# A change to a kernel

A Trainium2 kernel in Tile for eight cores. Each change is traced through the code before it is run; then its result is given, and at the end why.

## The inputs

From the reference program:

~~~python
D_MODEL = 1024
BATCH = 1
SEQ = 256
DEPTH = 2
N_META = 16
A_HEAD_DIM = 64
A_W = D_MODEL // 2
A_HEADS = A_W // A_HEAD_DIM
IDX_HEADS = 8
IDX_DIM = 64
TOPK_MAX = 256
B_HEAD_DIM = 64
B_HALF = B_HEAD_DIM // 2
B_W = D_MODEL // 4
B_HEADS = B_W // B_HEAD_DIM
C_HEAD_DIM = 64
C_W = D_MODEL // 4
C_HEADS = C_W // C_HEAD_DIM
RET_CHUNK = 128
ROPE_BASE = 10000.0
REL_BUCKETS = 32
REL_MAX_DIST = 128
D_FF = 4 * D_MODEL
Q_BLOCK = 128
EPS = 1e-6
IN_SIZES = (A_W, A_W, A_W, IDX_HEADS * IDX_DIM, IDX_DIM, IDX_HEADS, B_W, B_W, B_W, C_W, C_W, C_W, C_W)
IN_COLS = sum(IN_SIZES)
kernel_name = 'hybrid_dsa_diff_retention_block'
_first_inputs = setup_float32
_narrow_inputs = setup_float32
_drawn_inputs = setup_float32
def setup_float32(seed: int = 0) -> dict:
    key = jax.random.key(0)
    ks = jax.random.split(key, 16)
    def nrm(k, shape, scale):
        return jax.random.normal(k, shape, jnp.float32) * scale
    return {
        'x': nrm(ks[0], (BATCH, SEQ, D_MODEL), 1.0),
        'meta': nrm(ks[1], (N_META, D_MODEL), 1.0),
        'rel_bias': nrm(ks[2], (REL_BUCKETS, A_HEADS + B_HEADS), 0.5),
        'w_in': nrm(ks[3], (DEPTH, D_MODEL, IN_COLS), D_MODEL ** -0.5),
        'norm_mix': 1.0 + nrm(ks[4], (DEPTH, D_MODEL), 0.01),
        'diff_lambda': nrm(ks[5], (DEPTH, 4, B_HALF), 0.1),
        'diff_norm': 1.0 + nrm(ks[6], (DEPTH, B_HEAD_DIM), 0.01),
        'ret_norm': 1.0 + nrm(ks[7], (DEPTH, C_W), 0.01),
        'w_out': nrm(ks[8], (DEPTH, D_MODEL, D_MODEL), 0.5 * D_MODEL ** -0.5),
        'norm_ff': 1.0 + nrm(ks[9], (DEPTH, D_MODEL), 0.01),
        'w_ff1': nrm(ks[10], (DEPTH, D_MODEL, D_FF), D_MODEL ** -0.5),
        'w_ff2': nrm(ks[11], (DEPTH, D_FF, D_MODEL), 0.5 * D_FF ** -0.5),
        'final_norm': 1.0 + nrm(ks[12], (D_MODEL,), 0.01),
    }
def setup_float32(seed=0):
    import zlib
    import numpy as np
    out = dict(_first_inputs(seed))
    spreads = {}
    factors = {'norm_mix': 4.444,
     'diff_norm': 8.0,
     'ret_norm': 8.0,
     'norm_ff': 6.019,
     'final_norm': 5.776}
    for name, (base, spread) in spreads.items():
        noise = np.random.default_rng([zlib.crc32(name.encode()), seed]).standard_normal(out[name].shape)
        drawn = base * np.exp(spread * noise) if base else spread * noise
        out[name] = jnp.asarray(drawn.astype(out[name].dtype))
    for name, factor in factors.items():
        out[name] = (out[name] * factor).astype(out[name].dtype)
    return out
def setup_float32(seed=0):
    out = dict(_narrow_inputs(seed))
    wider = {'diff_norm': 11.67, 'ret_norm': 4.11, 'norm_ff': 3.48, 'final_norm': 6.5}
    for name, times in wider.items():
        mean = out[name].mean()
        out[name] = (mean + times * (out[name] - mean)).astype(out[name].dtype)
    return out
def setup_float32(seed=0):
    import zlib
    import numpy as np
    out = dict(_drawn_inputs(seed))
    spreads = {}
    factors = {}
    for name, (base, spread) in spreads.items():
        noise = np.random.default_rng([zlib.crc32(name.encode()), seed]).standard_normal(out[name].shape)
        drawn = base * np.exp(spread * noise) if base else spread * noise
        out[name] = jnp.asarray(drawn.astype(out[name].dtype))
    for name, factor in factors.items():
        out[name] = (out[name] * factor).astype(out[name].dtype)
    return out
def setup_inputs():
    return {k: jnp.asarray(v).astype(jnp.bfloat16) for k, v in setup_float32(0).items()}
~~~

## The kernel

This version passes the check below. Parts that the changes do not touch are left out, as marked.

~~~python
import math
import ml_dtypes
import numpy as np
import concourse.bass as bass
from concourse import mybir
BF = mybir.dt.bfloat16
F32 = mybir.dt.float32
AF = mybir.ActivationFunctionType
OP = mybir.AluOpType
AX = mybir.AxisListType
NPBF = ml_dtypes.bfloat16
T = 272
D = 1024
NQ = 34
NR = 32
L = 544
OFF = 271
NEG = -30000.0
BIGNEG = -1.0e30
TAKEN = -3.0e30
def input_shard_spec():
    c8 = ("core_a", "core_b", "hbm")
    return {
        "x": (None, c8, None),
        "meta": (c8, None),
        "w_ff1": (None, None, c8),
        "w_ff2": (None, c8, None),
    }
def _bucket(n):
    n = np.maximum(n, 0)
    nf = np.maximum(n, 1).astype(np.float32)
    large = 16 + (np.log(nf / np.float32(16)) / np.float32(math.log(128 / 16)) * np.float32(16)).astype(np.int32)
    large = np.minimum(large, 31)
    return np.where(n < 16, n, large)
# ... lines 35 to 75 left out
    at = 0
    def add(name, a):
        nonlocal at
        full = np.zeros((128, a.shape[1]), np.float32)
        full[:a.shape[0]] = a
        cols[name] = (at, a.shape[1])
        at += a.shape[1]
        parts.append(full)
# ... lines 84 to 136 left out
    def addf(name, a):
        nonlocal fat
        full = np.zeros((128, a.shape[1]), np.float32)
        full[:a.shape[0]] = a
        fcols[name] = (fat, a.shape[1])
        fat += a.shape[1]
        fparts.append(full)
# ... lines 144 to 167 left out
    def __init__(self, tc, eng):
        self.tc, self.eng = tc, eng
    def __getattr__(self, name):
        call = getattr(self.eng, name)
        def issue(*args, **kw):
            return self.tc.keep_in_program_order(call(*args, **kw))
        return issue
def kernel(tc, ins, outs):
# ... lines 176 to 178 left out
    pe, ve, ac, po, sp_ = (InOrder(tc, e) for e in (nc.tensor, nc.vector, nc.scalar, nc.gpsimd, nc.sync))
# ... lines 180 to 187 left out
    NC = t_core.shape[2]
# ... lines 189 to 191 left out
    with (
# ... lines 193 to 197 left out
        tc.tile_pool(name="dr", bufs=1, space=bass.MemoryType.DRAM) as dp,
    ):
        def ps(shape, dt=F32, tag="ps"):
            return pp.tile(shape, dt, name=tag, tag=tag, bufs={"ps": 4, "o": 2, "s": 2}[tag])
        def wk(name, shape, dt=F32):
            return kp.tile(shape, dt, name=name, tag=name)
        fz = cp.tile([128, 512], BF, name="fz")
        ve.memset(fz[:], 1.0)
        def fill(count, cols=512):
            t = ps([128, 512])
            for _ in range(count):
                pe.matmul(t[:, 0:cols], lhsT=fz[:, 0:128], rhs=fz[:, 0:cols], start=True, stop=True)
        ac.preload_act_table_set("natural_log_exp_and_others")
        xin = cp.tile([34, D], BF, name="xin")
        sp_.dma_start(out=xin[0:32, :], in_=ins["x"][0, :, :])
        sp_.dma_start(out=xin[32:34, :], in_=ins["meta"][:, :])
        cb = cp.tile([128, t_bf.shape[1]], BF, name="cb")
        ac.dma_start(out=cb[:, 0:256], in_=d_bf[:, 0:256])
        grow = cp.tile([48, 128], BF, name="grow")
        eps = cp.tile([128, 1], F32, name="eps")
        ve.memset(eps[:], 1e-6)
        ve.memset(grow[:], 0.0)
        grow_m = cp.tile([16, 128], BF, name="grow_m")
        ac.dma_start(out=grow_m[:], in_=ins["norm_mix"][:, :].rearrange("l (k p) -> (l k) p", p=128))
        caus = cp.tile([32, T], BF, name="caus")
        cf = cp.tile([128, t_f.shape[1]], F32, name="cf")
        t33s = cp.tile([32, 12], BF, name="t33s")
        dl = cp.tile([128, 256], BF, name="dl")
        e2 = cp.tile([8, 256], F32, name="e2")
        qsc = cp.tile([128, 2], F32, name="qsc")
        oh = cp.tile([33, L], BF, name="oh")
        po.dma_start(out=t33s[:], in_=ins["rel_bias"][:, :])
        po.dma_start(out=oh[:], in_=d_oh[:, :])
        po.dma_start(out=cf[:], in_=d_f[:, :])
        po.dma_start(out=dl[:], in_=ins["diff_lambda"][:, :, :].rearrange("a b c -> (a b c)").partition_broadcast(128))
        po.dma_start(out=grow[16:32, :], in_=ins["norm_ff"][:, :].rearrange("l (k p) -> (l k) p", p=128))
        def load_grow():
            for e in range(2):
                po.dma_start(out=grow[40:42, 64 * e:64 * e + 64], in_=ins["diff_norm"][:, :])
            po.dma_start(out=grow[42:46, :], in_=ins["ret_norm"][:, :].rearrange("l (k p) -> (l k) p", p=128))
            po.dma_start(out=grow[32:40, :], in_=ins["final_norm"][:].rearrange("(k p) -> k p", p=128))
        def load_small1():
            sp_.dma_start(out=caus[:], in_=d_caus[bass.ds(pid, 1), :, :].rearrange("o p f -> (o p) f"))
            sp_.dma_start(out=qsc[:], in_=d_qs[bass.ds(pid, 1), :, :].rearrange("o p f -> (o p) f"))
        def load_small2(g):
            ve.tensor_copy(cb[0:1, 256:257], g[:, 0, :])
            sp_.dma_start(out=cb[:, 256:], in_=d_bf[:, 256:])
        def B(name, rows=128):
            a, n = bcols[name]
            return cb[0:rows, a:a + n]
        def Fc(name, rows=128):
            a, n = fcols[name]
            return cf[0:rows, a:a + n]
        ident = B("ident")
        tcore = cp.tile([128, NC], BF, name="tcore_sb")
# ... lines 253 to 256 left out
        win = ins["w_in"]
        def chunked(t, src, K, step, gate=None):
            v = src.rearrange("(k p) c -> p k c", p=128)
            if gate is not None:
                ve.tensor_copy(t[0:1, 0:K:step, 0:1], gate.to_broadcast([1, K // step, 1]))
            for a in range(0, K, step):
                sp_.dma_start(out=t[:, a:a + step, :], in_=v[:, a:a + step, :])
        def wtile(name, cols, tag=None, K=8):
            return wp.tile([128, K, cols], BF, name=name, tag=tag or name)
        def wload(name, src, cols, step, gate=None, tag=None):
            t = wtile(name, cols, tag)
            chunked(t, src, 8, step, gate)
            return t
        def load_a(l, w, gate=None):
            t = wtile("wki%d" % l, 136)
            if gate is not None:
                ve.tensor_copy(t[0:1, 0:1, 64:65], gate)
            sp_.dma_start(out=t[:, :, 64:136], in_=win[l, :, 2048:2120].rearrange("(k p) c -> p k c", p=128))
            w["ki"] = t
        def load_k(l, w, gate=None):
            w["k"] = wload("wk%d" % l, win[l, :, bass.ds(koff, 128)], 128, 8, gate)
        def load_qi(l, w, ks, gate=None):
            if "qi" not in w:
                w["qi"] = wtile("wqi%d" % l, 512)
            v = win[l, :, 1536:2048].rearrange("(k p) c -> p k c", p=128)
            if gate is not None:
                ve.tensor_copy(w["qi"][0:1, 0:8:4, 0:1], gate.to_broadcast([1, 2, 1]))
            for a in ks:
                sp_.dma_start(out=w["qi"][:, a:a + 4, :], in_=v[:, a:a + 4, :])
        def load_q(l, w, gate=None):
            w["q"] = wload("wq%d" % l, win[l, :, bass.ds(qoff, 128)], 128, 8, gate)
        def load_core(gate):
            ve.tensor_copy(tcore[0:1, 0:1], gate[:, 0, :])
            sp_.dma_start(out=tcore[:], in_=d_core[bass.ds(pid, 1), :, :].rearrange("o p f -> (o p) f"))
        def load_v(l, w, gate=None):
            w["v"] = wload("wv%d" % l, win[l, :, bass.ds(voff, 128)], 128, 8, gate)
        def load_gc(l, w, gate=None):
            w["gc"] = wload("wgc%d" % l, win[l, :, 3656:3912], 256, 4, gate)
        def load_o(l, w, gate=None):
            w["o"] = wload("wo%d" % l, ins["w_out"][l, :, :], 1024, 1, gate, tag="wo")
        def load_f1(l, w, gate=None):
            w["f1"] = wload("wf1%d" % l, ins["w_ff1"][l, :, :], 512, 2, gate, tag="wf1")
        def load_f2(l, w, gate=None):
            t = wtile("wf2%d" % l, 1024, "wf2", 4)
            chunked(t, ins["w_ff2"][l, :, :], 4, 1, gate)
            w["f2"] = t
        W = [{}, {}]
# ... lines 304 to 307 left out
        lprod = cp.tile([128, 4, 32], F32, name="lprod")
        lsum = cp.tile([128, 4], F32, name="lsum")
        lexp = cp.tile([128, 4], F32, name="lexp")
        cvec = cp.tile([128, 2], F32, name="cvec")
        cvecm = cp.tile([48, 2], F32, name="cvecm")
        lam = cp.tile([128, 2], F32, name="lam")
        lam_init = [0.8 - 0.6 * math.exp(-0.3 * l) for l in range(2)]
        t33 = cp.tile([33, 16], BF, name="t33")
        rv_sb = cp.tile([16, L], BF, name="rv_sb")
        rv = dp.tile([16, L], BF, name="rv")
        rvt = rv[:, :]
        bias = [cp.tile([128, T], BF, name="bias%d" % t) for t in range(4)]
        biasm = cp.tile([48, T], BF, name="biasm")
        Ps = {}
        for nm_, rows_ in (("b0", 128), ("b1", 128), ("a0", 128), ("a1", 128), ("m", 48)):
            Ps[nm_] = cp.tile([rows_, 384], BF, name="P" + nm_)
            ve.memset(Ps[nm_][:, T:384], 0.0)
        qbA = cp.tile([128, 2, 384], BF, name="qbA")
        qbB = cp.tile([128, 2, 4, 32], BF, name="qbB")
        qbC = cp.tile([128, 2, 2, 32], BF, name="qbC")
        qm = cp.tile([128, 6, 48], BF, name="qm")
        qmf = qm[:].rearrange("p f c -> p (f c)")
        qmC = cp.tile([128, 2, 2, 2], BF, name="qmC")
        for t in (qbA, qbB, qbC, qm, qmC, biasm):
            ve.memset(t[:], 0.0)
        X = []
        for l in range(2):
            n = NQ if l == 0 else NR
            e = {}
            e["ki"] = xp.tile([128, 8, 2, NQ], BF, name="ki_all%d" % l)
            e["u"] = xp.tile([128, 8, NQ, 8], BF, name="u_all%d" % l)
            e["q"] = xp.tile([128, 8, n], BF, name="q_all%d" % l)
            e["K"] = xp.tile([128, 8, 384], BF, name="K_all%d" % l)
            ve.memset(e["K"][:, 6:8, T:384], 0.0)
            e["V"] = xp.tile([128, 8, 2, 128], BF, name="V_all%d" % l)
            e["Vm"] = xp.tile([128, 8, 128], BF, name="Vm_all%d" % l)
            for j in range(2):
                ac.activation(e["Vm"][:, 4 * j:4 * j + 4, :].rearrange("p f c -> p (f c)"), fz[:], AF.Copy, scale=0.0)
            for j in range(2):
                e["u2%d" % j] = xp.tile([128, 8, 4, n], BF, name="u2%d_all%d" % (j, l))
            for j in range(4):
                e["r%d" % j] = xp.tile([128, 8, 2, n], BF, name="r%d_%d" % (j, l))
            X.append(e)
        fin_all = xp.tile([128, 8, 256], BF, name="fin_all")
        shared = [t[:] for e in X for t in e.values()] + [fin_all[:]]
        gains_m = cp.tile([128, 16], F32, name="gains_m")
        gains = cp.tile([128, 48], F32, name="gains")
        Gs = [cp.tile([128, 4, NQ if l == 0 else NR], F32, name="G%d" % l) for l in range(2)]
        gd = cp.tile([128, 2], F32, name="gd")
        c80 = cp.tile([128, 1], F32, name="c80")
        ve.memset(c80[:], 80.0)
        ve.memset(t33[:], NEG)
        for l in range(2):
            ve.memset(Gs[l][:, 0:2, :], 0.0)
        h = wk("h0", [128, 8, NQ])
        fill(5)
        tp = ps([128, 8, NQ], BF)
        for k in range(8):
# ... lines 366 to 369 left out
        ve.tensor_copy(gains_m[:], gpm[:])
        fill(2)
        small = []
        def setup_gains():
            gp = ps([128, 48], BF)
            pe.transpose(gp[:], grow[:], ident[0:48, 0:48])
            ac.copy(gains[:], gp[:])
            for l in range(2):
                small.append(lambda l=l: ve.tensor_scalar(gd[:, l:l + 1], gains[:, 40 + l:41 + l], 1.0 - lam_init[l], None, OP.mult))
                small.append(lambda l=l: ve.tensor_scalar(Gs[l][:, 0:2, :], Gs[l][:, 0:2, :], gd[:, l:l + 1], None, OP.add))
        def setup_lam():
            dlv = dl[:].rearrange("p (a b c) -> p a b c", b=2, c=32)
            ve.tensor_mul(lprod[:], dlv[:, :, 0, :], dlv[:, :, 1, :])
            ve.tensor_reduce(lsum[:], lprod[:], axis=AX.X, op=OP.add)
        def setup_lam2():
            ac.activation(lexp[:], lsum[:], AF.Exp)
            small.append(lambda: ve.tensor_sub(lam[:], lexp[:, 1:4:2], lexp[:, 0:4:2]))
            for l in range(2):
                small.append(lambda l=l: ve.tensor_scalar(lam[:, l:l + 1], lam[:, l:l + 1], -lam_init[l], None, OP.add))
            for l in range(2):
                small.append(lambda l=l: ve.scalar_tensor_tensor(cvec[:, l:l + 1], Fc("cm")[:, 1:2], lam[:, l:l + 1], Fc("cm")[:, 0:1], OP.mult, OP.add))
                small.append(lambda l=l: ve.scalar_tensor_tensor(cvecm[:, l:l + 1], Fc("cmm", 48)[:, 1:2], lam[0:48, l:l + 1], Fc("cmm", 48)[:, 0:1], OP.mult, OP.add))
        def setup_rv():
            for a, n in ((0, 512), (512, 32)):
                rp = ps([16, n], tag="s")
                pe.matmul(rp[:], lhsT=t33[:], rhs=oh[:, a:a + n], start=True, stop=True)
                ac.copy(rv_sb[:, a:a + n], rp[:])
        def store_rv():
            sp_.dma_start(out=rv[:, :], in_=rv_sb[:])
        def load_bias(ts):
            for t in ts:
                src = bass.AP(tensor=rvt.tensor, offset=rvt.offset + 4 * t * L + 224 - pid * 32, ap=[[L, 4], [1, 32], [1, T]])
                sp_.dma_start(out=bias[t][:], in_=src)
        def load_biasm():
            for b in range(2):
                src = bass.AP(tensor=rvt.tensor, offset=rvt.offset + 8 * b * L + 270 - pid * 2, ap=[[L, 8], [1, 2], [1, T]])
                sp_.dma_start(out=biasm[32 * b:32 * b + 16, :], in_=src)
        def sumsq(sp, sq, k0, k1):
            for k in range(k0, k1):
                pe.matmul(sp[:], lhsT=B("ones"), rhs=sq[:, k, :], start=k == 0, stop=k == 7)
        def rstd(sp, n, power):
            ln = wk("lnv", [128, n])
            ac.activation(ln[:], sp[:], AF.Ln, bias=eps[:], scale=1.0 / D)
            r = wk("rstd", [128, n])
            ac.activation(r[:], ln[:], AF.Exp, scale=power)
            return r
        with tc.collective(replica_groups=[list(range(8))], shared_outs=shared, sems=28) as cc:
            sems = list(cc.sems)
            def gather(dst, src, pat):
                s = sems.pop(0)
                inc = cc.remote_dma_broadcast_einops(dst, src, remote_sem=s, repeat=pat)
                cc.wait_inc(s, inc, acquire=[dst])
            def a2a(dst, src, pat):
                s = sems.pop(0)
                inc = cc.remote_dma_broadcast_einops(dst, src, remote_sem=s, rearrange=pat)
                cc.wait_inc(s, inc, acquire=[dst])
            def front(l):
                n = NQ
                f = {"hg": wk("hg", [128, 8, n]), "hi": wk("hi", [128, 8, n], BF), "lo": wk("lo", [128, 8, n], BF),
                     "sq": wk("sq", [128, 8, n], BF), "sp": ps([128, n]), "kip": ps([128, n], tag="o")}
                return f
            def front_piece(l, f, h, k0, k1):
                w = W[l]
                s = slice(k0, k1)
                ac.activation(f["sq"][:, s, :], h[:, s, :], AF.Square)
                ve.tensor_mul(f["hg"][:, s, :], h[:, s, :], gains_m[:, 8 * l + k0:8 * l + k1].unsqueeze(2).to_broadcast([128, k1 - k0, NQ]))
                ve.tensor_copy(f["hi"][:, s, :], f["hg"][:, s, :])
                ve.tensor_sub(f["lo"][:, s, :], f["hg"][:, s, :], f["hi"][:, s, :])
            def front_mm(l, f, k0, k1):
                w = W[l]
                sumsq(f["sp"], f["sq"], k0, k1)
                for us in ("hi", "lo"):
                    for k in range(k0, k1):
                        pe.matmul(f["kip"][:], lhsT=w["ki"][:, k, 0:128], rhs=f[us][:, k, :],
                                  start=k == 0 and us == "hi", stop=k == 7 and us == "lo")
            def proj_wi(f, w, ks, uss=("hi", "lo")):
                if "wip" not in f:
                    f["wip"] = ps([8, NR])
                for us in uss:
                    for k in ks:
                        pe.matmul(f["wip"][:], lhsT=w["ki"][:, k, 128:136], rhs=f[us][:, k, 0:NR], start=k == 0 and us == "hi", stop=k == 7 and us == "lo")
            def proj_qi(f, w, ks, uss=("hi", "lo")):
                if "qip" not in f:
                    f["qip"] = ps([128, 4, NR], tag="o")
                for k in ks:
                    for us in uss:
                        for m in range(4):
                            pe.matmul(f["qip"][:, m, :], lhsT=w["qi"][:, k, 128 * m:128 * m + 128], rhs=f[us][:, k, 0:NR],
                                      start=k == 0 and m == 0 and us == "hi", stop=k == 7 and m == 3 and us == "lo")
            def make_wsel(wis):
                wsel = []
                for t in range(2):
                    wbp = ps([128, NR])
                    pe.matmul(wbp[:], lhsT=e2[:, 128 * t:128 * t + 128], rhs=wis[:], start=True, stop=True)
                    ws = wk("wsel%d" % t, [128, NR])
                    ve.tensor_mul(ws[:], wbp[:], Fc("delta"))
                    wsel.append(ws)
                return wsel
            def caus_bias():
                t = ps([32, T], tag="o")
                pe.matmul(t[:], lhsT=ident[0:32, 0:32], rhs=caus[:], start=True, stop=False)
                return t
            F = front(0)
            for l in range(2):
                w, x = W[l], X[l]
                n = NQ if l == 0 else NR
                metas = l == 0
                if l == 0:
                    po.tensor_copy(w["ki"][:, :, 0:64], w["ki"][:, :, 64:128])
                    load_grow()
                    front_piece(0, F, h, 0, 8)
# ... lines 481 to 489 left out
                gather(x["ki"][:].rearrange("p r a q -> p r (a q)"), khl[:].rearrange("p a q -> p (a q)"), "R p f -> S p R f")
                uht = wk("uh", [128, NQ, 8], BF)
                uh = uht[:].rearrange("p q k -> p k q")
                ve.tensor_mul(uh, F["hg"][:], r[:].unsqueeze(1).to_broadcast([128, 8, NQ]))
                gather(x["u"][:].rearrange("p r a q -> p r (a q)"), uht[:].rearrange("p a q -> p (a q)"), "R p f -> S p R f")
                g = khl[0:1, 0:1, 0:1]
                gu = uht[0:1, 0:1, 0:1]
                if l == 0:
                    load_k(0, w, gu)
                    load_small2(gu)
                else:
                    load_v(1, w, gu)
                    load_gc(1, w, gu)
                if l == 0:
# ... lines 504 to 514 left out
                    load_bias((0, 1))
                    fill(1)
                    proj_qi(F, w, range(4, 8))
                    wsel = make_wsel(wis)
                else:
                    proj_wi(F, w, range(6), ("lo",))
                    proj_wi(F, w, range(6, 8))
# ... lines 522 to 526 left out
                    proj_qi(F, w, range(6, 8))
                    fill(1)
                qip = F["qip"]
                qhi = wk("qhi", [128, 4, NR], BF)
                ac.copy(qhi[:], qip[:])
                qlo = wk("qlo", [128, 4, NR], BF)
                ve.tensor_sub(qlo[:], qip[:], qhi[:])
# ... lines 534 to 546 left out
                for t in range(2):
                    rr = wk("relu%d" % t, [128, T])
                    if t == 0:
                        ac.activation(rr[:], dpss[t][:], AF.Relu)
                    else:
                        ve.tensor_scalar(rr[:], dpss[t][:], 0.0, None, OP.max)
                    rel.append(rr)
                fill(2)
                for t in range(2):
                    pe.matmul(sps[:], lhsT=wsel[t][:], rhs=rel[t][:], start=False, stop=t == 1)
# ... lines 557 to 561 left out
                def tmax(r):
                    ve.max(top8[:, r, :], (sps if r == 0 else wrk)[:])
                    if small:
                        small.pop(0)()
                def trep(r):
                    ve.match_replace(wrk[:], top8[:, r, :], (sps if r == 0 else wrk)[:], TAKEN)
                    if small:
                        small.pop(0)()
                tmax(0)
                trep(0)
# ... lines 572 to 574 left out
                ksb = wk("ksb", [128, T], BF)
                ac.copy(ksb[:], kps[:])
                kt1 = wk("kt1", [128, T])
                po.tensor_mul(kt1[:], ksb[:], cosk)
                kpp = ps([128, T], tag="s")
                pe.matmul(kpp[:], lhsT=B("perm"), rhs=ksb[:], start=True, stop=True)
# ... lines 581 to 583 left out
                    tmax(2)
                    trep(2)
                kt2 = wk("kt2", [128, T])
                ve.tensor_mul(kt2[:], kpp[:], sink)
                kr = wk("kr", [128, T], BF)
                ve.tensor_add(kr[:], kt1[:], kt2[:])
                if l == 0:
                    load_gc(0, w, kr[0:1, 0:1].unsqueeze(1))
                qps = ps([128, 8, n], tag="s")
                for k in range(8):
                    pe.matmul(qps[:], lhsT=w["q"][:, k, :], rhs=x["u"][:, :, 0:n, k], start=k == 0, stop=k == 7)
                qsb = wk("qsb", [128, 8, n], BF)
                ac.activation(qsb[:], qps[:], AF.Copy, scale=qsc[:, 0:1])
                xq = x["q"]
                a2a(xq[:], qsb[:], "R p S f -> S p R f")
                gather(x["K"][:, :, 0:T], kr[:], "R p f -> S p R f")
                vmp = ps([16, 128])
                for k in range(8):
                    pe.matmul(vmp[:], lhsT=uf[:, 256:T, k], rhs=w["v"][:, k, :], start=k == 0, stop=k == 7)
                vms = wk("vms", [16, 128], BF)
                ac.copy(vms[:], vmp[:])
                gather(x["Vm"][0:16], vms[:], "R p f -> S p R f")
                vps = ps([128, 2, 128])
                for j in range(2):
                    for k in range(8):
                        pe.matmul(vps[:, j, :], lhsT=uf[:, 128 * j:128 * j + 128, k], rhs=w["v"][:, k, :],
                                  start=k == 0 and j == 0, stop=k == 7 and j == 1)
                vsb = wk("vsb", [128, 2, 128], BF)
                ac.copy(vsb[:], vps[:])
                gather(x["V"][:].rearrange("p r j c -> p r (j c)"), vsb[:].rearrange("p j c -> p (j c)"), "R p f -> S p R f")
                fill(3)
                for m in range(4):
                    po.tensor_copy(qbB[32 * m:32 * m + 32, :, m, :], xq[32 * m:32 * m + 32, 4:6, 0:NR])
                qcs = xq[:, 6:8, :]
                qt1 = wk("qt1", [128, 2, n])
                po.tensor_mul(qt1[:], qcs, cosq[:, 0:n].unsqueeze(1).to_broadcast([128, 2, n]))
                qpp = ps([128, 2, n])
                pe.matmul(qpp[:], lhsT=B("perm"), rhs=qcs, start=True, stop=True)
                for e in range(2):
                    a, b = 64 * e, 64 * e + 64
                    ac.copy(qbA[a:b, :, :].rearrange("p a (g y) -> p a g y", y=192)[:, :, :, 32 * e:32 * e + 32],
                            xq[a:b, 0:4, 0:NR].rearrange("p (a g) q -> p a g q", g=2))
                if metas:
                    for m in range(4):
                        ac.copy(qmf[32 * m:32 * m + 32, 176:288].rearrange("p (t y) -> p t y", y=56)[:, :, 48 + 2 * m:50 + 2 * m],
                                xq[32 * m:32 * m + 32, 4:6, NR:NQ])
                    for e in range(2):
                        a, b = 64 * e, 64 * e + 64
                        ac.copy(qmf[a:b, 0:208].rearrange("p (f y) -> p f y", y=52)[:, :, 2 * e:2 * e + 2], xq[a:b, 0:4, NR:NQ])
                K, V, Vm = x["K"], x["V"], x["Vm"]
                kts = ((0, 128, 128), (128, 256, 128), (256, 272, 16))
                def inject(dst, lhsT, src, stop=False, start=True):
                    dv = dst.rearrange("p (r q) -> p r q", q=NQ)
                    pe.matmul(dv[:, :, 0:NR], lhsT=lhsT, rhs=src[:, 16:T], start=start, stop=False)
                    pe.matmul(dv[:, :, NR:NQ], lhsT=lhsT, rhs=src[:, 0:16], start=False, stop=stop)
                def rowmax(sp_, rows, tag):
                    nm = wk("nm" + tag, [rows, 1])
                    ve.tensor_reduce(nm[:], sp_, axis=AX.X, op=OP.max, negate=True)
                    return nm
                def expo(sp_, nm, rows, tag):
                    P = Ps[tag]
                    sm = wk("sm" + tag, [rows, 1])
                    ac.activation(P[:, 0:T], sp_, AF.Exp, bias=nm[:], accum_out=sm[:])
                    return P, sm
                def recip(sm, rows, tag):
                    rs = wk("rs" + tag, [rows, 1])
                    ve.reciprocal(rs[:], sm[:])
                    return rs
                def trans(P, dg, cols):
                    tps = ps([128, 3, cols])
                    for kt, (a, b, kn) in enumerate(kts):
                        pe.matmul(tps[:, kt, :], lhsT=P[:, a:a + 128], rhs=dg, start=True, stop=True)
                    return tps
                both = ((slice(0, 128), slice(0, 2)), (slice(0, 16), slice(2, 3)))
                pta = [wk("pta%d%d" % (t, l), [128, 3, 4, n], BF) for t in range(2)]
                ptb = [wk("ptb%d%d" % (t, l), [128, 3, 2, n], BF) for t in range(2)]
                ptc = wk("ptc%d" % l, [128, 3, 4, n], BF)
                def pv(Ot, j, pt, c):
                    for kt in range(3):
                        f = pt_f[j]
                        lh = V[:, f, kt, :] if kt < 2 else Vm[:, f, :]
                        pe.matmul(Ot[:, f % 4, :], lhsT=lh, rhs=pt[:, kt, 2 * c:2 * c + 2, :].rearrange("p x q -> p (x q)"), start=kt == 0, stop=kt == 2)
                pt_f = list(range(8))
                sbs = [ps([128, T]) for _ in range(2)]
                for t in range(2):
                    inject(sbs[t][:], B("anti"), bias[2 + t])
                def rounds(a, b):
                    for r in range(a, b):
                        tmax(r)
                        trep(r)
                rounds(3 if l == 0 else 2, 5)
                tmax(5)
                qt2 = wk("qt2", [128, 2, n])
                ve.tensor_mul(qt2[:], qpp[:], sinq[:, 0:n].unsqueeze(1).to_broadcast([128, 2, n]))
                trep(5)
                for e in range(2):
                    a, b = 64 * e, 64 * e + 64
                    po.tensor_add(qbC[a:b, :, e, :], qt1[a:b, :, 0:NR], qt2[a:b, :, 0:NR])
                if metas:
                    for e in range(2):
                        a, b = 64 * e, 64 * e + 64
                        po.tensor_add(qmC[a:b, :, e, :], qt1[a:b, :, NR:NQ], qt2[a:b, :, NR:NQ])
                for t in range(2):
                    pe.matmul(sbs[t][:], lhsT=qbB[:, t, :, :].rearrange("p m q -> p (m q)"), rhs=K[:, 4 + t, 0:T], start=False, stop=True)
                if metas:
                    sm_ = ps([48, T])
                    inject(sm_[:], B("antim", 48), biasm)
                sas = [ps([128, T], tag="s") for _ in range(2)]
                for t in range(2):
                    inject(sas[t][:], B("anti"), bias[t])
                for t in range(2):
                    for g in range(2):
                        pe.matmul(sas[t][:], lhsT=qbA[:, t, 128 * g:128 * g + 128], rhs=K[:, 2 * t + g, 0:T], start=False, stop=False)
                cps = ps([128, 3, 136])
                for kt, (a, b, kn) in enumerate(kts):
                    for f in range(2):
                        pe.matmul(cps[:, kt, 64 * f:64 * f + 64], lhsT=K[:, 6 + f, a:a + 128],
                                  rhs=qbC[:, f, :, :].rearrange("p e q -> p (e q)"), start=True, stop=True)
                    if metas:
                        for f in range(2):
                            pe.matmul(cps[:, kt, 128 + 4 * f:132 + 4 * f], lhsT=K[:, 6 + f, a:a + 128],
                                      rhs=qmC[:, f, :, :].rearrange("p e q -> p (e q)"), start=True, stop=True)
                if metas:
                    for f in range(6):
                        pe.matmul(sm_[:], lhsT=qm[:, f, :], rhs=K[:, f, 0:T], start=False, stop=f == 5)
                gps = ps([128, 2, n], tag="o")
                for m in range(2):
                    for k in range(8):
                        pe.matmul(gps[:, m, :], lhsT=w["gc"][:, k, 128 * m:128 * m + 128], rhs=uh[:, k, 0:n],
                                  start=k == 0 and m == 0, stop=k == 7 and m == 1)
                fill(1 if l == 0 else 2)
                dtv = DT.rearrange("p (k x q) -> p k x q", k=3, x=4)
                dtm = DTm.rearrange("p (k x q) -> p k x q", k=3, x=4)
                def mulc():
                    ve.tensor_mul(ptc[:, :, :, 0:NR], cps[:, :, 0:128].rearrange("p k (x q) -> p k x q", x=4), dtv[:, :, :, :])
                    if metas:
                        ve.tensor_mul(ptc[:, :, :, NR:NQ], cps[:, :, 128:136].rearrange("p k (x q) -> p k x q", x=4), dtm[:, :, :, :])
                def diagb(t):
                    rs = recip(pb[t][1], 128, "b%d" % t)
                    dg = wk("dgb%d" % t, [128, 64], BF)
                    po.tensor_scalar(dg[:], B("selb"), rs[:], cvec[:, l:l + 1], OP.mult, OP.mult)
                    return dg
                def diaga(t):
                    rs = recip(pa[t][1], 128, "a%d" % t)
                    dg = wk("dga%d" % t, [128, 128], BF)
                    ve.tensor_scalar(dg[:], ident, rs[:], None, OP.mult)
                    return dg
                def copyb(t):
                    ac.copy(ptb[t][:, :, :, 0:NR], tpb[t][:].rearrange("p k (x q) -> p k x q", x=2))
                def copya(t):
                    v = tpa[t][:].rearrange("p k (x q) -> p k x q", x=4)
                    if t == 1:
                        ac.copy(pta[t][:, :, :, 0:NR], v)
                    else:
                        ve.tensor_copy(pta[t][:, :, :, 0:NR], v)
                g = vsb[0:1, 0:1, 0:1]
                load_o(l, w, g)
                load_f1(l, w, g)
                tmax(6)
                nmb = [rowmax(sbs[0][:], 128, "b0")]
                trep(6)
                nmb.append(rowmax(sbs[1][:], 128, "b1"))
                pb = [expo(sbs[t][:], nmb[t], 128, "b%d" % t) for t in range(2)]
                tmax(7)
                dgb = [diagb(0)]
                tpb = [trans(pb[0][0], dgb[0][:], 64)]
                fill(1)
                copyb(0)
                trep(7)
                dgb.append(diagb(1))
                msk = wk("msk", [32, T], BF)
                ve.tensor_scalar(msk[:], wrk[:], -2.0e30, NEG, OP.is_gt, OP.mult)
                for t in range(2):
                    inject(sas[t][:], B("dup", 32), msk, stop=True, start=False)
                if metas:
                    nmm = rowmax(sm_[:], 48, "m")
                nma = [rowmax(sas[0][:], 128, "a0")]
                nma.append(rowmax(sas[1][:], 128, "a1"))
                mulc()
                tpb.append(trans(pb[1][0], dgb[1][:], 64))
                copyb(1)
                gt = wk("gt", [128, 2, n])
                ac.activation(gt[:], gps[:], AF.Relu, bias=c80[:])
                G = Gs[l]
                for f in range(2):
                    ac.activation(G[:, 2 + f, :], gps[:, f, :], AF.Copy, scale=gains[:, 42 + 2 * l + f:43 + 2 * l + f])
                ac.activation(gt[:], gt[:], AF.Exp, scale=-1.0, bias=c80[:])
                ac.activation(gt[:], gt[:], AF.Ln, bias=1.0)
                ac.activation(gt[:], gt[:], AF.Exp, scale=-1.0)
                po.tensor_mul(G[:, 2:4, :], G[:, 2:4, :], gt[:])
                if metas:
                    Pm, smm = expo(sm_[:], nmm, 48, "m")
                pa = [expo(sas[t][:], nma[t], 128, "a%d" % t) for t in range(2)]
                OB = ps([128, 4, 2 * n], tag="o")
                OA = ps([128, 4, 2 * n], tag="o")
                dga = [diaga(0)]
                if metas:
                    rsm = recip(smm, 48, "m")
                    dgm = wk("dgm", [48, 24], BF)
                    po.tensor_scalar(dgm[:], B("selm", 48), rsm[:], cvecm[:, l:l + 1], OP.mult, OP.mult)
                dga.append(diaga(1))
                if not metas:
                    for t in range(2):
                        pv(OB, 4 + t, ptb[t], 0)
                for f in (6, 7):
                    pv(OB, f, ptc, f - 6)
                cat = wk("cat", [128, 8, n], BF)
                xsq = wk("xsq", [128, 4, n], BF)
                xg = wk("xg", [128, 4, n])
                xl = wk("xl", [128, 4, n])
                mps = ps([128, 4, n])
                def bc_out():
                    for e in range(2):
                        a, b = 64 * e, 64 * e + 64
                        ac.activation(xsq[a:b, :, :], OB[a:b, :, n * e:n * e + n], AF.Square)
                def bc_gain():
                    for e in range(2):
                        a, b = 64 * e, 64 * e + 64
                        ve.tensor_mul(xg[a:b, :, :], OB[a:b, :, n * e:n * e + n], G[a:b, :, :])
                def bc_norm():
                    pe.matmul(mps[:], lhsT=B("blk"), rhs=xsq[:], start=True, stop=True)
                    ac.activation(xl[:], mps[:], AF.Ln, bias=eps[:], scale=1.0 / 64)
                    ac.activation(xl[:], xl[:], AF.Exp, scale=-0.5)
                    bc_gain()
                def cata(t, e, eng):
                    a, b = 64 * e, 64 * e + 64
                    (eng.copy if eng is ac else eng.tensor_copy)(cat[a:b, 2 * t:2 * t + 2, :], OA[a:b, 2 * t:2 * t + 2, n * e:n * e + n])
                def pva(t):
                    for g in range(2):
                        pv(OA, 2 * t + g, pta[t], g)
                    for e in range(2):
                        cata(t, e, ve)
                tpa = [trans(pa[0][0], dga[0][:], 128)]
                copya(0)
                if metas:
                    tpm = trans(Pm, dgm[:], 24)
                    tpm4 = tpm[:].rearrange("p k (x q) -> p k x q", q=2)
                    for pt, x0, nx in ((ptb[0], 8, 2), (ptb[1], 10, 2), (pta[0], 0, 4), (pta[1], 4, 4)):
                        ac.copy(pt[:, :, :, NR:NQ], tpm4[:, :, x0:x0 + nx, :])
                else:
                    bc_out()
                tpa.append(trans(pa[1][0], dga[1][:], 128))
                copya(1)
                if metas:
                    for t in range(2):
                        pv(OB, 4 + t, ptb[t], 0)
                    bc_out()
                    pva(0)
                    bc_norm()
                else:
                    bc_norm()
                    pva(0)
                ve.tensor_mul(cat[:, 4:8, :], xg[:], xl[:])
                pva(1)
                ops = [ps([128, 4, n]) for _ in range(2)]
                def oproj(cs, j, first=False, last=False):
                    for c in cs:
                        for f in range(4):
                            o = 512 * j + 128 * f
                            pe.matmul(ops[j][:, f, :], lhsT=w["o"][:, c, o:o + 128], rhs=cat[:, c, :],
                                      start=first and c == cs[0] and f == 0, stop=last and c == cs[-1] and f == 3)
                for j in range(2):
                    oproj((0, 1) if metas else (6, 7, 4, 5), j, first=True)
                for j in range(2):
                    oproj((6, 7, 4, 5) if metas else (0, 1), j)
                for j in range(2):
                    oproj((2, 3), j, last=True)
                h2 = wk("h2", [128, 8, n])
                u2 = wk("u2", [128, 8, n], BF)
                sq2 = wk("sq2", [128, 8, n], BF)
                for j in range(2):
                    s = slice(4 * j, 4 * j + 4)
                    ve.tensor_add(h2[:, s, :], h[:, s, 0:n], ops[j][:])
                    ve.tensor_mul(u2[:, s, :], h2[:, s, :], gains[:, 16 + 8 * l + 4 * j:20 + 8 * l + 4 * j].unsqueeze(2).to_broadcast([128, 4, n]))
                    gather(x["u2%d" % j][:].rearrange("p r a q -> p r (a q)"), u2[:, s, :].rearrange("p a q -> p (a q)"), "R p f -> S p R f")
                    ac.activation(sq2[:, s, :], h2[:, s, :], AF.Square)
                sp2 = ps([128, n])
                fill(2)
                sumsq(sp2, sq2, 0, 4)
                fill(1)
                sumsq(sp2, sq2, 4, 8)
                fill(3)
                r2 = rstd(sp2, n, -1.0)
                g = u2[0:1, 4:5, 0:1]
# ... lines 868 to 871 left out
                N = 8 * n
                f1s = [ps([128, N]) for _ in range(4)]
                fs = []
                for j in range(2):
                    for m in range(4):
                        for k in range(4):
                            pe.matmul(f1s[m][:], lhsT=w["f1"][:, 4 * j + k, 128 * m:128 * m + 128], rhs=x["u2%d" % j][:, :, k, :],
                                      start=j == 0 and k == 0, stop=j == 1 and k == 3)
                for m in range(4):
                    rl = wk("rl%d" % (m % 2), [128, N])
                    fm = wk("fm%d" % m, [128, N], BF)
                    ac.activation(rl[:], f1s[m][:], AF.Relu)
                    ve.tensor_mul(fm[:], rl[:], f1s[m][:])
                    fs.append(fm)
                hn = wk("hres%d" % l, [128, 8, n])
                if l == 0:
                    po.tensor_copy(W[1]["ki"][:, :, 0:64], W[1]["ki"][:, :, 64:128])
                def ff2(p2, ft, m):
                    pe.matmul(p2[:], lhsT=w["f2"][:, m, 128 * ft:128 * ft + 128], rhs=fs[m][:], start=m == 0, stop=m == 3)
                for half in range(2):
                    p2s = [ps([128, 8, n], tag=("o", "o", "s", "s")[i] if half == 0 else "ps") for i in range(4)]
                    if half == 0:
                        for m in range(3):
                            for f in range(4):
                                ff2(p2s[f], f, m)
                    for f in range(4):
                        for m in range(3 if half == 0 else 0, 4):
                            ff2(p2s[f], 4 * half + f, m)
                    for qq in range(2):
                        q = 2 * half + qq
                        part = wk("part%d" % q, [128, 8, 2, n], BF)
                        ve.tensor_copy(part[:, :, 0, :], p2s[2 * qq][:])
                        ac.copy(part[:, :, 1, :], p2s[2 * qq + 1][:])
                        rx = x["r%d" % q]
                        a2a(rx[:].rearrange("p r a q -> p r (a q)"), part[:].rearrange("p s a q -> p s (a q)"), "R p S f -> S p R f")
                if l == 0:
                    g = part[0:1, 0:1, 0, 0:1]
                    load_k(1, W[1], g)
                    load_q(1, W[1], g)
                nxt = front(1) if l == 0 else {"hg": wk("hg", [128, 8, n]), "sq": wk("sq", [128, 8, n], BF), "sp": ps([128, n])}
                def epi(k0, k1):
                    if l == 0:
                        front_piece(1, nxt, hn, k0, k1)
                        return
                    s = slice(k0, k1)
                    ac.activation(nxt["sq"][:, s, :], hn[:, s, :], AF.Square)
                    ve.tensor_mul(nxt["hg"][:, s, :], hn[:, s, :], gains[:, 32 + k0:32 + k1].unsqueeze(2).to_broadcast([128, k1 - k0, n]))
                def epi_mm(k0, k1):
                    if l == 0:
                        front_mm(1, nxt, k0, k1)
                    else:
                        sumsq(nxt["sp"], nxt["sq"], k0, k1)
                rsc = [wk("rsc%d" % q, [128, 2, n]) for q in range(4)]
                def gat(q):
                    rps = ps([128, 2, n], tag=("o", "o", "s", "s")[q])
                    rx = x["r%d" % q]
                    for r in range(8):
                        pe.matmul(rps[:], lhsT=ident, rhs=rx[:, r, :, :], start=r == 0, stop=r == 7)
                    ve.tensor_mul(rsc[q][:], rps[:], r2[:].unsqueeze(1).to_broadcast([128, 2, n]))
                def addh(q):
                    s = slice(2 * q, 2 * q + 2)
                    ve.tensor_add(hn[:, s, :], h2[:, s, :], rsc[q][:])
# ... lines 934 to 939 left out
                epi(0, 6)
                fill(2)
                gat(3)
                addh(3)
                epi_mm(0, 6)
                if l == 0:
                    fill(1)
                epi(6, 8)
                if l == 0:
# ... lines 949 to 952 left out
                F = nxt
# ... lines 954 to 968 left out
            for j in range(4):
                (sp_ if j % 2 == 0 else ac).dma_start(
                    out=out[0, :, 256 * j:256 * j + 256].rearrange("(r p) f -> p r f", p=32), in_=fin_all[32 * j:32 * j + 32, :, :])
~~~

## The check

Each version is built for the chip and then run in the instruction-level simulator with its race detector on. The run must end, and the outputs must be finite and agree with the reference within bounds. A version can fail by a data race, a semaphore race, a deadlock, NaN or inf, wrong values, a read of memory that it has not written, or a refusal by the build. The simulator fills memory that was never written with NaN and refuses most reads of bytes that still belong to an earlier tile. Tile gives a tile its slot at its first write; tiles of one tag take their slots in the order in which the code first writes them, while other ready work may be reordered; a deadlock over slots is found when the kernel is built. The race detector takes semaphore waits and drains, with what follows from them, as order. Queue order serves between TensorE's matmuls and transposes, except in the row-tile case below; on another engine it does not order a compute instruction's write after an earlier compute instruction's read, whatever the distance. It also counts as data races, when nothing orders them, two engines on one PSUM bank and 32-partition quadrant, reads included; two matmuls from different row tiles of one tiling mode into one bank and quadrant; and two Pool instructions in which different Q7 cores both read or both write the same 16 partitions, the cores being counted from each operand's start partition. A wait on an engine's compute instruction covers its earlier compute instructions. Most reads of SBUF or PSUM bytes last written under another tensor's name are refused, padding included.

## Change 1, to the kernel above

~~~diff
--- before.py
+++ after.py
@@ -611,6 +611,32 @@
                 vsb = wk("vsb", [128, 2, 128], BF)
                 ac.copy(vsb[:], vps[:])
                 gather(x["V"][:].rearrange("p r j c -> p r (j c)"), vsb[:].rearrange("p j c -> p (j c)"), "R p f -> S p R f")
+                G = Gs[l]
+                gt = wk("gt", [128, 2, n])
+                def gc_mm():
+                    gps = ps([128, 2, n], tag="o")
+                    for m in range(2):
+                        for k in range(8):
+                            pe.matmul(gps[:, m, :], lhsT=w["gc"][:, k, 128 * m:128 * m + 128], rhs=uh[:, k, 0:n],
+                                      start=k == 0 and m == 0, stop=k == 7 and m == 1)
+                    return gps
+                def gc_clip():
+                    ve.tensor_scalar(gt[:], gps[:], -80.0, None, OP.max)
+                def gc_sig():
+                    ac.activation(gt[:], gt[:], AF.Exp, scale=-1.0)
+                    ac.activation(gt[:], gt[:], AF.Ln, bias=1.0)
+                    ac.activation(gt[:], gt[:], AF.Exp, scale=-1.0)
+                def gc_gain():
+                    for f in range(2):
+                        ve.scalar_tensor_tensor(G[:, 2 + f, :], gps[:, f, :], gains[:, 42 + 2 * l + f:43 + 2 * l + f], gt[:, f, :], OP.mult, OP.mult)
+                if not metas:
+                    gps = gc_mm()
+                    gcopy = wk("gcopy", [128, 2, n])
+                    ac.copy(gcopy[:], gps[:])
+                    gps = gcopy
+                    small.append(gc_clip)
+                    small.append(gc_sig)
+                    small.append(gc_gain)
                 fill(3)
                 for m in range(4):
                     po.tensor_copy(qbB[32 * m:32 * m + 32, :, m, :], xq[32 * m:32 * m + 32, 4:6, 0:NR])
@@ -706,11 +732,6 @@
                 if metas:
                     for f in range(6):
                         pe.matmul(sm_[:], lhsT=qm[:, f, :], rhs=K[:, f, 0:T], start=False, stop=f == 5)
-                gps = ps([128, 2, n], tag="o")
-                for m in range(2):
-                    for k in range(8):
-                        pe.matmul(gps[:, m, :], lhsT=w["gc"][:, k, 128 * m:128 * m + 128], rhs=uh[:, k, 0:n],
-                                  start=k == 0 and m == 0, stop=k == 7 and m == 1)
                 fill(1 if l == 0 else 2)
                 dtv = DT.rearrange("p (k x q) -> p k x q", k=3, x=4)
                 dtm = DTm.rearrange("p (k x q) -> p k x q", k=3, x=4)
@@ -747,7 +768,6 @@
                 tmax(7)
                 dgb = [diagb(0)]
                 tpb = [trans(pb[0][0], dgb[0][:], 64)]
-                fill(1)
                 copyb(0)
                 trep(7)
                 dgb.append(diagb(1))
@@ -761,19 +781,18 @@
                 nma.append(rowmax(sas[1][:], 128, "a1"))
                 mulc()
                 tpb.append(trans(pb[1][0], dgb[1][:], 64))
-                copyb(1)
-                gt = wk("gt", [128, 2, n])
-                ac.activation(gt[:], gps[:], AF.Relu, bias=c80[:])
-                G = Gs[l]
-                for f in range(2):
-                    ac.activation(G[:, 2 + f, :], gps[:, f, :], AF.Copy, scale=gains[:, 42 + 2 * l + f:43 + 2 * l + f])
-                ac.activation(gt[:], gt[:], AF.Exp, scale=-1.0, bias=c80[:])
-                ac.activation(gt[:], gt[:], AF.Ln, bias=1.0)
-                ac.activation(gt[:], gt[:], AF.Exp, scale=-1.0)
-                po.tensor_mul(G[:, 2:4, :], G[:, 2:4, :], gt[:])
                 if metas:
+                    gp_ = gc_mm()
+                    gps = wk("gcopy", [128, 2, n])
+                    ve.tensor_copy(gps[:], gp_[:])
+                    gc_clip()
                     Pm, smm = expo(sm_[:], nmm, 48, "m")
+                else:
+                    copyb(1)
                 pa = [expo(sas[t][:], nma[t], 128, "a%d" % t) for t in range(2)]
+                if metas:
+                    copyb(1)
+                    gc_sig()
                 OB = ps([128, 4, 2 * n], tag="o")
                 OA = ps([128, 4, 2 * n], tag="o")
                 dga = [diaga(0)]
@@ -829,6 +848,7 @@
                         pv(OB, 4 + t, ptb[t], 0)
                     bc_out()
                     pva(0)
+                    gc_gain()
                     bc_norm()
                 else:
                     bc_norm()
~~~

### Trace

1. The hunks in order.
- Hunk 1, after the V gather: binds `G = Gs[l]` and the tile `gt` earlier. It defines `gc_mm` (PSUM tag "o"), `gc_clip` (VectorE), `gc_sig` (ScalarE) and `gc_gain` (VectorE). For l=1 it runs `gc_mm` at once, copies to the new SBUF tile "gcopy", and queues three entries on `small`.
- Hunk 2: removes the old gate matmuls before `fill(1 if l == 0 else 2)`.
- Hunk 3: removes a `fill(1)`, one "ps" tile, between `trans(pb[0]...)` and `copyb(0)`.
- Hunk 4: removes the Relu/Copy/Exp/Pool product chain. For l=0 it puts `gc_mm`, copy, clip before `Pm`, then `copyb(1)` and `gc_sig` after `pa`. For l=1 `copyb(1)` stays in place.
- Hunk 5: for l=0, `gc_gain()` goes before `bc_norm()`.

2. Does the late-bound `gps` name the right tile? Inside `gc_mm`, `gps = ps(...)` is local. `gc_clip` and `gc_gain` read the outer `gps`. For l=1 it is `gps = gcopy` before any append. For l=0 it is `gps = wk("gcopy", ...)`, followed by `ve.tensor_copy(gps[:], gp_[:])`, before `gc_clip()`. Every use in l=0 precedes the rebinding in l=1, and l=1's entries must drain while l is still 1, which step 3 counts.

3. Do the queued entries run before `bc_gain` reads G? The printed l=0 appends come to 4 for the gains, 7 for lambda. Printed pops in l=0 are tmax/trep(0), (2), (3) to (5), 6 and 7, at least 14, so eleven entries can drain if appended early; the append sites are left out. In l=1, after the new appends, `rounds(2, 5)` gives six pops, then rounds 5, 6 and 7 give six more. With `small` empty, tmax(2) pops clip, trep(2) pops sig and tmax(3) pops gain. G[:, 2:4] is therefore written well before `bc_norm`, and in this order: gt clipped, gt passed through three activations, gt multiplied.

4. Same question for l=0. `gc_clip` is direct, `gc_sig` follows `copyb(1)`, `gc_gain` comes after `pva(0)`, and `bc_norm` calls `bc_gain` only after that. The reader `G[a:b, :, :]` sees columns 2 and 3 written over all 34 elements. Columns 0:2 still come from `setup_gains`.

5. Is the arithmetic equal? Before: relu(x+80), then exp(80 − that), which is exp(−max(x, −80)). Now: max(x, −80), then Exp with scale −1. The largest value is e^80, about 5.5e34, finite in fp32. A large positive x gives 0, then Ln 1 = 0, then 1. The product was x·gain·sigmoid and `scalar_tensor_tensor` computes (gps·gain)·gt. No new NaN path appears.

6. Are the operands legal? `ve.tensor_scalar(gt[:], gps[:], -80.0, None, OP.max)` is SBUF fp32 to SBUF. `scalar_tensor_tensor` has two fp32 SBUF inputs and a [128,1] SBUF pointer `gains[:, 42+2l+f]`, all starting at partition 0. The Trainium skill warns of a VectorE instruction whose two SBUF inputs start in different quadrants; here they are equal. The column index reaches 45, inside 48. gains rows 42:46 come from `ret_norm`, as for the removed `AF.Copy`. Shapes are [128, n] throughout. No Pool instruction touches PSUM, and one Pool op goes away.

7. PSUM tag "o", two slots. In l=1 the first-write order is kip, qip, sps, kps, gps, OB, OA, as before; only the time of gps moves. `ac.copy(gcopy[:], gps[:])` frees gps, so OB and OA find slots. In l=0 the order is again sps, kps, gp_, OB, OA: `gc_mm` precedes the first pv on OB, and `ve.tensor_copy` frees gp_.

8. Does l=0 cycle between TensorE, VectorE and ScalarE? TensorE: inject msk, tpb[1], `gc_mm`. VectorE: msk, nmm, nma, mulc, copy of gp_, `gc_clip`, then the `diaga` reciprocal. ScalarE: copyb(0), Pm, pa, copyb(1), `gc_sig`. Pm needs nmm and sm_; pa needs nma and the injects; neither waits on tpb[1] or `gc_mm`. `gc_sig` needs clip, which needs `gc_mm`. `diaga` needs pa, issued before `gc_sig`. All edges run forward.

9. Does the lost fill deadlock tag "ps", with four slots? In l=0: sbs0, sbs1, sm_, cps, fill, tpb0, tpb1. After both pb expos two slots free up; the fill takes one and releases it, and tpb0 and tpb1 can use two. Even under strict rotation tpb1 lands on sm_'s slot, waiting for Pm, which ScalarE issues before copyb(1) and which needs nothing later on TensorE. Under rotation tpa0 takes cps's slot, free after mulc, then tpm, then tpa1 on tpb0's slot after copyb(0). In l=1: qpp, sbs0, sbs1, cps, fill on qpp's slot (released by qt2), tpb0, tpb1 on sbs1's slot, tpa0 on cps's. The pattern holds.

10. Inputs of the early l=1 gate matmul: `load_gc(1, w, gu)` stands near the top of l=1, before this point, into its own tag wgc1. `uh` is l=1's uht, already used for the u gather. Tile orders the DMA write before the matmul. The start flag is set only at k=0, m=0, so one clear covers both m halves of the bank; m=1 finds clear bits and overwrites.

11. ScalarE in l=1: `ac.copy(gcopy)` precedes the qbA copies and waits on TensorE's gate matmuls, which wait on weights only. `gc_sig` waits on tmax(2) and clip; VectorE's tmax(2) waits on wrk. Nothing there depends on a later ScalarE op.

12. Tiles: gt and gcopy are fully written before being read, under their own names, in both layers. The new tag holds 272 bytes of data per buffer per partition; pool sizes are left out, so no total can be formed.

13. Weighing: no fault found. The riskiest new access is `gc_gain` reading gt and writing G. It is closed in l=1 by the twelve pops from `rounds(2, 5)` on, and in l=0 by `gc_gain()` standing before `bc_norm()`. What remains open is space and left-out lines. The forecast is a pass.

Verdict before the run: it passes the check (chance of passing: 88 in 100).

### Result

The version passed the check.

## Why change 1 passed

A near version deadlocked:

~~~text
concourse.bass_interp.DeadlockException: Deadlock detected!
Tile o_720 (needed by I-770, InstMatmult from kernel.py::173) is waiting for a slot of tag 'o' (without tag= or offset=, a tile's tag is its name) of pool 'ps' (bufs=2); all of that tag's slots are held by o_691, o_719.
If the tiles on a line above must be live at the same time, raise bufs= for their tag or give some of them another tag.
Core 0, ins I-771, InstMatmult from kernel.py::173 deadlocked waiting for instruction I-770, InstMatmult from kernel.py::173 to start in instruction I-771
[cut]
~~~

From that version to this one:

~~~diff
--- before.py
+++ after.py
@@ -783,5 +783,7 @@
                 tpb.append(trans(pb[1][0], dgb[1][:], 64))
                 if metas:
-                    gps = gc_mm()
+                    gp_ = gc_mm()
+                    gps = wk("gcopy", [128, 2, n])
+                    ve.tensor_copy(gps[:], gp_[:])
                     gc_clip()
                     Pm, smm = expo(sm_[:], nmm, 48, "m")
~~~

The tightest place is PSUM tag "o" in layer 0, which has two slots: `bufs={"ps": 4, "o": 2, "s": 2}[tag]`. The gate sums, OB and OA take it in that order. OB stays live until `bc_gain()` inside `bc_norm()`. `gc_gain()` is issued after `pva(0)`, whose `cata` copies read OA, and VectorE calls keep program order through `InOrder`.

If `gc_gain` read the PSUM gate tile, that tile and OB would fill both slots. OA's first matmul would wait for a release that itself follows OA's readers. The line `ve.tensor_copy(gps[:], gp_[:])` breaks this. The tile's only reader is now a copy placed ahead of OB and OA, and the later gate steps read SBUF tile "gcopy".

The near version had `gps = gc_mm()` in that place. Its message says `o_720` waits while `o_691` and `o_719` hold all of tag 'o'; by the order of first writes these are OA, the gate tile and OB. The build found the cycle, so no program resulted. The rule, that a tile keeps its slot until its last reader is done, shows in the message's held slots. Before the change, the Relu and Copy activations read the gate tile ahead of OA, so its slot came free in time.

On a chip. No chip run of this version is shown, and a pass in the simulator leaves that open.

The trace in hindsight. The forecast was right. Step 7 decided it: "`ve.tensor_copy` frees gp_" is the release that the near version lacks. It did not trace what happens without that copy, and step 13 named gt and G as the riskiest access instead.

Step 11 is false in "which wait on weights only": the gate matmuls also read `uh`, need a slot of tag "o", and follow the V matmuls on TensorE. Its conclusion stands, as none of these needs a later ScalarE call. Step 6 is loose in "Shapes are [128, n] throughout": that holds for `gc_gain`, while `gc_clip` works on [128, 2, n], and nothing turns on it.

Recounted and right: 11 entries in layer 0, 14 printed pops, 12 pops in layer 1, column 45, 272 bytes of data.

Step 3 rested on left-out append sites, and step 12 on unprinted pool sizes. The result settles space, and the values under the check.

To carry over. When a reader of a PSUM tile is moved later, list the tiles first written to the same tag before that reader and count the slots still held. Where the reader follows readers of a tile that cannot get a slot, an early copy to SBUF is one way to release the slot in time.
